# A change to a kernel

A Trainium2 kernel in raw Bass. Each change is traced through the code before it is run; then its result is given, and at the end why.

## The inputs

From the reference program:

~~~python
D_MODEL = 2048
BATCH = 1
SEQ = 256
DEPTH = 1
DEC_BATCH = 8
DEC_SEQ = 4
PAST_LEN = 2048
PAGE_SIZE = 128
MIX_A = D_MODEL // 2
MIX_B = D_MODEL - MIX_A
A_HEAD = 64
A_HEADS = MIX_A // A_HEAD
A_DECAY_RANK = 64
A_ICL_RANK = 64
A_GATE_RANK = 128
A_GN_EPS = A_HEAD * 1e-5
B_HEADS = 4
B_DV = MIX_B // B_HEADS
B_DQK = B_DV // 2
B_CONV = 4
B_CHUNK = 64
PEER_HEADS = 8
PEER_NKEYS = 128
PEER_NEXP = PEER_NKEYS * PEER_NKEYS
PEER_DKEY = 256
PEER_TOPK = 16
PEER_BLOCK = 128
NORM_EPS = 1e-6
A_SHIFT_COLS = 3 * MIX_A + A_DECAY_RANK + A_ICL_RANK + A_GATE_RANK
B_QK_COLS = 2 * B_HEADS * B_DQK
B_REST_COLS = 2 * MIX_B + 2 * B_HEADS
N_IN = A_SHIFT_COLS + B_QK_COLS + B_REST_COLS
A_SPLITS = (MIX_A, 2 * MIX_A, 3 * MIX_A, 3 * MIX_A + A_DECAY_RANK, 3 * MIX_A + A_DECAY_RANK + A_ICL_RANK)
B_SPLITS = (MIX_B, 2 * MIX_B, 2 * MIX_B + B_HEADS)
kernel_name = 'hybrid_rwkv7_mlstm_peer_step'
~~~

The reference program's inputs, by name, type and shape:

~~~text
x_prompt: float32 [1, 256, 2048]
x_sample: float32 [8, 4, 2048]
c_prompt: float32 [1, 2048]
c_sample: float32 [8, 2048]
state_rwkv_shift: float32 [1, 8, 3328]
state_rwkv_wkv: float32 [1, 8, 16, 64, 64]
state_mlstm_conv: float32 [1, 8, 3, 1024]
state_mlstm_C: float32 [1, 8, 4, 128, 256]
state_mlstm_n: float32 [1, 8, 4, 128]
state_mlstm_m: float32 [1, 8, 4]
w_ada: float32 [1, 2048, 12288]
b_ada: float32 [1, 12288]
norm_mix_g: float32 [1, 2048]
w_in: float32 [1, 2048, 6408]
a_mu: float32 [1, 3328]
a_w0: float32 [1, 1024]
a_w2: float32 [1, 64, 1024]
a_a0: float32 [1, 1024]
a_a2: float32 [1, 64, 1024]
a_g2: float32 [1, 128, 1024]
a_kk: float32 [1, 1024]
a_ka: float32 [1, 1024]
a_rk: float32 [1, 16, 64]
a_lnw: float32 [1, 1024]
a_lnb: float32 [1, 1024]
b_conv_w: float32 [1, 4, 1024]
b_conv_b: float32 [1, 1024]
b_ig_bias: float32 [1, 4]
b_fg_bias: float32 [1, 4]
b_norm_g: float32 [1, 1024]
w_out: float32 [1, 2048, 2048]
norm_ffn_g: float32 [1, 2048]
peer_wq: float32 [1, 2048, 2048]
peer_keys: float32 [1, 2, 8, 128, 128]
peer_u: float32 [1, 16384, 2048]
peer_v: float32 [1, 16384, 2048]
w_ada_final: float32 [2048, 4096]
b_ada_final: float32 [4096]
norm_final_g: float32 [2048]
~~~

## The kernel

This version passes the check below. Parts that the changes do not touch are left out, as marked.

~~~python
import math
from contextlib import ExitStack
import numpy as np
import concourse.bass as bass
from concourse import mybir
F32 = mybir.dt.float32
F32R = mybir.dt.float32r
U32 = mybir.dt.uint32
ALU = mybir.AluOpType
ACT = mybir.ActivationFunctionType
AX = mybir.AxisListType
P = 128
D = 2048
KT = D // P
TP, NB, TS = 256, 8, 4
SM = NB * TS
N = TP + SM
NS = NB + 1
MIX = D // 2
MT = MIX // P
AH, AHD = 16, 64
SHIFT = 3 * MIX + 256
AT = SHIFT // P
# ... lines 24 to 32 left out
    at, out = 0, {}
# ... lines 34 to 38 left out
LEVELS = 6
# ... lines 40 to 42 left out
PRM, PRM_N = columns([
# ... lines 44 to 46 left out
ARENA = 53208
RING_SLOTS = 4
M_CST0 = 0
M_MODS = M_CST0 + CST0_N
# ... lines 51 to 54 left out
M_SILC = M_CST1 + (CST1_N + 7) // 8 * 8
AUX, AUX_N = columns([("n0", NB * BH), ("m0", NB), ("conv", MT * NB * 3), ("shift", AT * NB), ("wg", KT * 36),
                      ("w2", MIX), ("a2", MIX), ("g2", MIX)])
M_AUX = M_SILC + KT * 32
# ... lines 59 to 61 left out
M_Q = M_H + KT * N
# ... lines 63 to 80 left out
def constants():
# ... lines 82 to 84 left out
        at, n = cols[name]
# ... lines 86 to 115 left out
    at, n = CST1["sel"]
# ... lines 117 to 122 left out
    fold = np.zeros((P, 4 * NS))
# ... lines 124 to 136 left out
def build(nc, T):
    ctx = ExitStack()
    with ctx:
        kept = ctx.enter_context(nc.sbuf_tensor("kept", [P, M_BASE], F32))
        staged = ctx.enter_context(nc.sbuf_tensor("staged", [P, ARENA - M_BASE], F32))
        ps = [ctx.enter_context(nc.psum_tensor(f"bank{i}", [P, 512], F32)) for i in range(8)]
        sems = {}
        def S(name):
            if name not in sems:
                sems[name] = ctx.enter_context(nc.semaphore(name))
            return sems[name]
        def words(at, *dims, rows=P, first=0):
            mem, at = (kept, at) if at < M_BASE else (staged, at - M_BASE)
            v = mem[first:first + rows, at:at + math.prod(dims)]
            if len(dims) > 1:
                names = "abcd"[:len(dims)]
                v = v.rearrange(f"p ({' '.join(names)}) -> p {' '.join(names)}", **dict(zip(names[1:], dims[1:])))
            return v
        def cst0(name, rows=P):
            return words(M_CST0 + CST0[name][0], CST0[name][1], rows=rows)
        def cst1(name, *dims, rows=P):
            return words(M_CST1 + CST1[name][0], *(dims or (CST1[name][1],)), rows=rows)
        def prm(name, i=None, n=1, rows=P, first=0):
            at, size = PRM[name]
            return words(M_PRM + at + (i or 0), n if i is not None else size, rows=rows, first=first)
        def aux(name, *dims, rows=P):
            return words(M_AUX + AUX[name][0], *(dims or (AUX[name][1],)), rows=rows)
        def over(v, axis, n):
            v = v.unsqueeze(axis)
            return v.broadcast_to([n if i == axis else d for i, d in enumerate(v.shape)])
        ident, ones, iota = cst0("ident"), cst0("ones"), cst0("iota")
        blk = cst1("blk")
        mods = words(M_MODS, 8, KT, NS)
        SH_A, SC_A, G_A, SH_C, SC_C, G_C, SH_F, SC_F = range(8)
# ... lines 171 to 176 stand in the diff
        xsq = words(M_Q + KT * N, KT, N)
        rms = words(M_Q + 2 * KT * N, 2, N)
        gain = words(M_Q + 2 * KT * N + 2 * N, KT, NS)
        craw = words(M_Q + 2 * KT * N + 2 * N + KT * NS, KT, NS)
        csig = words(M_Q + 2 * KT * N + 2 * N + 2 * KT * NS, KT, NS)
        q0 = M_Q
        ZQW = TP + 3 + NB * 7
        ZQS = ZQW + 5
        zq = words(q0, 2, ZQS)
# ... lines 186 to 197 left out
        ZXW = TP + 1 + NB * 5
        zx = words(q4, 2, ZXW + 1)
        zd = words(q4 + 2 * (ZXW + 1), 2, ZXW + 1)
        q5 = M_Q + (q4 + 4 * (ZXW + 1) - M_Q + 7) // 8 * 8
# ... lines 202 to 224 left out
        za = ARENA - (2 * MT + 2) * N
# ... lines 226 to 316 left out
        def parts(name, at, *dims):
            t = nc.alloc_sbuf_tensor_at(name, [P, math.prod(dims)], F32R, offset=base + 4 * at)[:, :]
            if len(dims) > 1:
                names = "abcd"[:len(dims)]
                t = t.rearrange(f"p ({' '.join(names)}) -> p {' '.join(names)}", **dict(zip(names[1:], dims[1:])))
            return t
        ring_lo = parts("ring_lo", M_RING, RING_SLOTS, D)
        hi_front = [parts("hi_front0", q5, D), parts("hi_front1", M_ADAS, D)]
# ... lines 325 to 331 stand in the diff
        def samp(v):
            names = " ".join("xyz"[:len(v.shape) - 2])
            return v[..., TP:N].rearrange(f"p {names} (b t) -> p {names} b t", t=TS)
        ADA_TILES, Z_TILES = KT, 2 * AT - 2
# ... lines 336 to 342 stand in the diff
        segments = [("u", 0), ("u", 1), ("v", 0), ("u", 2), ("v", 1), ("u", 3), ("v", 2), ("v", 3)]
        n_end = n_p + len(segments) * SEG
        landed = [S(f"slot{i}_landed") for i in range(RING_SLOTS)]
# ... lines 346 to 379 left out
        def t_sums(it, level, q, e):
            last = level == LEVELS - 1
            return (4 * (LEVELS - 2) + 2) * it + 4 * (level - 1) + (q if last else 2 * q + e) + 1
# ... lines 383 to 385 left out
        GRAMS, MASKS, X_SUMS = 8 * PAIRS, LEVELS * PAIRS, 2 * LEVELS * PAIRS
# ... lines 387 to 399 stand in the diff
        def _(sp):
            def load(n, src, i=0, wait=True):
                if wait:
                    sp.wait_ge(used, i * RING_SLOTS + (n - RING_SLOTS + 1))
                sp.dma_start(ring[n % RING_SLOTS], src).then_inc(landed[n % RING_SLOTS], 16)
            def ada(j):
                part = ada_order[j]
                w, at = (T["w_ada"], part * D) if part < 6 else (T["w_adaf"], (part - 6) * D)
                for b in range(4):
                    for q in range(4):
                        n = ada_tile(j, b) + q
                        src = w[q * 512:(q + 1) * 512, at + b * 512:at + (b + 1) * 512]
                        if n >= RING_SLOTS:
                            sp.wait_ge(used, n - RING_SLOTS + 1)
                        sp.dma_start(ring[n % RING_SLOTS].rearrange("p (k c) -> p k c", k=4),
                                     src.rearrange("(k p) c -> p k c", p=P)).then_inc(landed[n % RING_SLOTS], 16)
            def tiles(n, src, count, at=0):
                with sp.Fori(0, count // RING_SLOTS) as i:
                    for j in range(RING_SLOTS):
                        load(n + j, src[bass.ds(i * RING_SLOTS + (at + j), 1)].rearrange("o p c -> (o p) c"), i)
            def load_gates(q, i, slot):
# ... lines 421 to 433 stand in the diff
            v_dram = T["peer_v"].rearrange("(a b) d -> b a d", b=NK)
            for s, (what, q) in enumerate(segments):
                n0 = n_p + s * SEG
                if s == 3:
                    for slot in range(2):
                        sp.wait_ge(S(f"gates_stored{slot}"), 16 * (2 * GATE_BODIES + 1))
# ... lines 440 to 448 left out
                else:
                    for half in range(2):
                        with sp.Fori(0, SEG // 16) as i:
                            for j in range(8):
# ... lines 453 to 455 left out
                                sp.wait_ge(used, i * 8 + (n - RING_SLOTS + 1))
# ... lines 457 to 460 left out
            sp.wait_ge(S("y_done"), 1)
            for b in range(4):
                sp.wait_ge(S("y_done_act"), 2 * b + 2)
                sp.wait_ge(S("y_done_pool"), 2 * b + 2)
                sp.dma_start(T["y"][:, 4 * b:4 * b + 4], yn[:, 4 * b:4 * b + 4]).then_inc(S("y_stored"), 16)
            sp.wait_ge(S("y_stored"), 64)
        @block.gpsimd
        def _(pool):
            for name, count in (("z_free", 2), ("zq_free", 2), ("zx_free", 2), ("out_free", 2), ("q_free", 2),
                                ("hot_done", 3), ("gelu_done", 4), ("gates_copied", 3), ("gates_stored0", 16),
                                ("gates_stored1", 16), ("g_mul", 3), ("x1_squared", 1), ("gates_applied", 2)):
                pool.sem_inc(S(name), count)
            def store_c(h):
                pool.wait_ge(S("upd_used"), (h + 1) * NS)
                pool.dma_start(T["c_s"][h], cring[:, h % 2]).then_inc(S(f"c_stored{h % 2}"), 16)
                pool.dma_start(T["c_p"][h], c_out[:, h % 2]).then_inc(S(f"cp_stored{h % 2}"), 16)
            def lo(n, i=0):
                for c in range(2):
                    cols = slice(c * D // 2, (c + 1) * D // 2)
                    pool.wait_ge(S("hi_ready"), i * 8 + (2 * dense_index(n) + c + 1))
                    pool.tensor_tensor(ring_lo[:, n % RING_SLOTS, cols], ring[n % RING_SLOTS][:, cols],
                                       hi_slot(n)[:, cols].bitcast(F32), ALU.subtract).then_inc(S("lo_ready"), 1)
# ... lines 483 to 507 left out
            for p in range(PAIRS):
# ... lines 509 to 524 left out
                if p == 0:
                    pool.wait_ge(S("rk_made"), 2)
                    pool.tensor_tensor(k, k, over(prm("rk"), 2, N), ALU.mult).then_inc(S("rk_ready"), 1)
            pool.wait_ge(S("y_sum"), CH - 2)
            pool.dma_start(wkv_s, T["wkv0"]).then_inc(S("wkv_landed"), 16)
# ... lines 530 to 534 left out
            pool.tensor_tensor(vm, over(vtok_s2, 2, NB), over(over(cst1("seq"), 1, 4), 3, AHD), ALU.mult).then_inc(S("vm_ready"), 1)
            pool.wait_ge(S("state_step"), CH)
            pool.dma_start(T["wkv_p"], state).then_inc(S("wkv_stored"), 16)
            pool.wait_ge(S("wkv_new"), MT)
            pool.dma_start(T["wkv_s"], wkv_s).then_inc(S("wkv_stored"), 16)
            pool.wait_ge(S("wkv_stored"), 32)
            pool.wait_ge(S("gated"), MT)
            pool.dma_start(x1, T["x"]).then_inc(S("reloaded"), 16)
            pool.dma_start(keys, T["keys"]).then_inc(S("reloaded"), 16)
# ... lines 544 to 549 left out
            for kt in H2_POOL:
                h2_kt = h2[:, kt, 0:TP]
                pool.wait_ge(S("xn_ready"), xn_made(kt))
                pool.tensor_scalar(h2_kt, h2_kt, mods[:, SH_C, kt, 0:1], None, ALU.add).then_inc(S("pool_shift"), 1)
# ... lines 554 to 566 left out
        def _(pe):
            def matmul(out, lhsT, rhs, start=True, stop=True):
                return pe.matmul(out, lhsT, rhs, start=start, stop=stop)
            def turn(out, in_):
                return pe.transpose(out, in_, ident[0:in_.shape[0], 0:in_.shape[0]])
            def norm_sum(sq, first, bank, parts, step=0):
                for kt in range(parts):
                    if kt == 0 or step:
                        pe.wait_ge(S("squares"), first + kt * step)
                    mm = matmul(ps[bank][:, 0:N], ones, sq[:, kt, :], kt == 0, kt == parts - 1)
# ... lines 577 to 584 stand in the diff
            def ada_step(j, quarter, q):
# ... lines 586 to 593 stand in the diff
                for i in range(4):
                    for g in range(4):
                        mm = matmul(out[32 * g:32 * g + 32, 0:P], silc[:, 4 * q + i, :],
# ... lines 597 to 615 stand in the diff
                        if kt % 4 == 0:
                            pe.wait_ge(S("act_split"), SPLIT_BASE["h2"] + 1 + sum(t < kt + 4 for t in H2_DVE))
                            pe.wait_ge(S("pool_split"), sum(t < kt + 4 for t in H2_POOL))
                    elif split and kt % SPLITS[split][0] == 0:
                        pe.wait_ge(S("act_split"), SPLIT_BASE[split] + SPLITS[split][1] * (kt // SPLITS[split][0] + 1))
                    cols = slice(kt * P, (kt + 1) * P)
                    for e, (w, a) in enumerate(((w_hi, hi), (w_hi, lo), (w_lo, hi))):
                        mm = matmul(ps[bank][:, 0:N], w[:, cols], a[:, kt, :], kt == 0 and e == 0,
                                    kt == KT - 1 and e == 2)
                mm.then_inc(used, 1)
            def turn_picks(b):
                w = P if b < 2 else SM
# ... lines 628 to 634 stand in the diff
            norm_sum(xsq, 1, 0, KT)
            def shift_turn(b):
                pe.wait_ge(S("ada_copied"), 4 + b + 1)
                if b:
                    pe.wait_ge(S("mods_raw"), 1 + b)
                matmul(ps[3][:, b * 4 * NS:(b + 1) * 4 * NS], adas[:, b * P:(b + 1) * P], cst1("fold")
                       ).then_inc(S("ada_turned"), 1)
# ... lines 642 to 652 left out
                    if b and q == 3:
                        gate_part(b - 1)
# ... lines 655 to 668 stand in the diff
            pe.wait_ge(S("exp_done"), 2)
            for u in range(2 * BH):
# ... lines 671 to 673 left out
                matmul(ps[2 + u % 2][:, 0:N], cst1("sel", BH, P, rows=BH)[:, h, :],
# ... lines 675 to 677 left out
            pe.wait_ge(S("z_free"), 52)
# ... lines 679 to 705 left out
            for h in range(BH):
# ... lines 707 to 732 left out
                for u in range(NS):
# ... lines 734 to 737 left out
                        mm = matmul(out, kwm[:, u, :], vtok_s[:, h, :])
                    else:
# ... lines 740 to 747 stand in the diff
                pe.wait_ge(S("hsq_ready"), h + 1)
                pe.wait_ge(S("upd_used"), h * NS + NS - 1)
# ... lines 750 to 756 stand in the diff
            for f in range(MT):
                for q, w in enumerate((aux("w2"), aux("a2"))):
# ... lines 759 to 769 left out
            for i, f in enumerate(HEAD_ORDER):
                if i >= 4:
                    pe.wait_ge(S("kk_done"), i - 3)
                matmul(ps[head_bank(f)][:, 0:N], cst1("sel")[head_rows(f), (f % 4) * P:(f % 4 + 1) * P],
                       words(M_AUX, N, rows=8, first=head_rows(f).start)).then_inc(S("kk_spread"), 1)
# ... lines 775 to 777 left out
            for p in range(PAIRS):
# ... lines 779 to 824 left out
                for i in range(LEVELS):
# ... lines 826 to 840 left out
                    for q in range(2):
                        if i:
                            pe.wait_ge(S("x_copied"), x_copies(p, i, q))
# ... lines 844 to 850 stand in the diff
                    for h in range(4 * g, 4 * g + 4):
# ... lines 852 to 1084 left out
            def v_tile(n, i, first, last, taken, gelus=None):
# ... lines 1086 to 1092 left out
                for dt, e in turns:
# ... lines 1094 to 1099 left out
                    cols = slice((e * 8 + dt) * P, (e * 8 + dt + 1) * P)
# ... lines 1101 to 1133 left out
        def _(act):
# ... lines 1135 to 1138 left out
            def copy(out, in_):
                return act.activation(out, in_, ACT.Copy)
            def root(out, in_, scale, bias):
                return act.activation(out, in_, ACT.Sqrt, bias=bias, scale=scale)
            def norm_root(roots, c, bank):
                act.wait_ge(S("square_sum"), c)
                root(roots[:, 0, :], ps[bank][:, 0:N], 1.0 / D, eps).then_inc(S("norm_root"), 1)
            def ada_take(j, quarter):
                act.wait_ge(used, ada_tile(j, quarter) + 4)
                copy(adas[:, quarter * P:(quarter + 1) * P], ada_bank(j, quarter)[:, 0:P]).then_inc(S("ada_copied"), 1)
            def ada_store(j):
# ... lines 1150 to 1165 stand in the diff
                    act.wait_ge(used, i * 4 + (n - 1))
                for c in range(2):
                    cols = slice(c * D // 2, (c + 1) * D // 2)
                    copy(hi_slot(n)[:, cols], ring[n % RING_SLOTS][:, cols]).then_inc(S("hi_ready"), 1)
            def split_hi(src, dst, half, name):
                copy(dst[:, half * 8:(half + 1) * 8], src[:, half * 8:(half + 1) * 8]).then_inc(S("act_hi"), 1)
            act.dma_start(craw, T["c"]).then_inc(S("cond_in"), 16)
            act.dma_start(words(M_PRM, PRM_N), T["prm"]).then_inc(S("const_in"), 16)
            act.dma_start(words(M_CST0, CST0_N), T["cst0"]).then_inc(S("const_in"), 16)
            act.dma_start(words(M_CST1, CST1_N), T["cst1"]).then_inc(S("const_in"), 16)
            for half in range(2):
                act.dma_start(xT[:, half * 8:(half + 1) * 8], T["x"][:, half * 8:(half + 1) * 8]).then_inc(S("const_in"), 16)
# ... lines 1178 to 1183 left out
            activate(csig, craw, ACT.Sigmoid).then_inc(S("cond_sig"), 1)
# ... lines 1185 to 1192 left out
            copy(wg_hi, aux("wg", KT, 36)).then_inc(S("act_hi"), 1)
            for b in range(4):
                if b == 3:
                    hi(n_z)
                if b == 0:
                    ada_store(0)
                ada_take(1, b)
                kts = slice(4 * b, 4 * b + 4)
# ... lines 1201 to 1218 stand in the diff
                    copy(zq[:, j % 2, 3:TP + 3], ps[j % 2][:, 0:TP])
                    copy(zqs[:, j % 2, :, 3:7], ps[j % 2][:, TP:N].rearrange("p (b t) -> p b t", t=TS)).then_inc(S("z_free"), 1)
                    copy(zqs[:, j % 2, :, 0:3],
                         conv0[:, bass.ds(i * 4 + j, 1)].rearrange("p o b t -> p (o b) t")).then_inc(S("zq_full"), 1)
                    act.wait_ge(S("conv_ready"), i * 4 + (j + 1))
# ... lines 1224 to 1234 stand in the diff
                             ACT.Sigmoid).then_inc(S("z_free"), 1)
            act.wait_ge(S("exp_arg"), 1)
# ... lines 1237 to 1243 left out
            shift0 = aux("shift", AT, NB)
            def take_z(i, j, n):
                act.wait_ge(used, i * 4 + (n_z + 24 + n + 1))
                if n < 24:
                    hi(n_z + 24 + n + 2, i)
                act.wait_ge(S("zx_free"), i * 4 + (n + 1))
                copy(zx[:, j % 2, 1:TP + 1], ps[j % 2][:, 0:TP])
# ... lines 1251 to 1257 stand in the diff
                take_z(0, j, 24 + j)
            act.wait_ge(S("zx_free"), AT + 2)
            activate(low[0:64, 0, :], low[0:64, 0, :], ACT.Tanh)
            activate(low[:, 1, :], low[:, 1, :], ACT.Sigmoid).then_inc(S("low_ready"), 1)
            for u in range(2 * BH):
                act.wait_ge(S("bc_ready"), u + 1)
                copy(bc[:, u // BH, u % BH, :], ps[2 + u % 2][:, 0:N]).then_inc(S("bc_done"), 1)
# ... lines 1265 to 1273 left out
            for h in range(BH):
                act.wait_ge(S("num_used"), h + 1)
# ... lines 1276 to 1287 stand in the diff
            act.wait_ge(S("c_new"), BH)
            for f in range(MT):
                for q, dst, bias in ((0, sig, "w0"), (1, B, "a0")):
                    act.wait_ge(S("low_sum"), 2 * f + q + 1)
                    activate(dst[:, f, :], ps[2 * q + f % 2][:, 0:N], ACT.Sigmoid, bias=prm(bias, f)).then_inc(S("low_used"), 1)
            act.wait_ge(S("kk_sum"), 1)
            root(headed, ps[4][64:128, 0:N], 1.0, prm("zero", 0, rows=64, first=64)).then_inc(S("kk_root"), 1)
# ... lines 1295 to 1310 left out
            for p in range(PAIRS):
                for u, dst in enumerate((vtok2, ktok2, G, AV)):
                    for half in range(2):
# ... lines 1314 to 1317 left out
                        copy(out, ps[4 + half][:, :].rearrange("p (h x) -> p h x", h=8)).then_inc(S("tok_done"), 1)
# ... lines 1319 to 1322 left out
                for half in range(2):
                    act.wait_ge(S("akv_ready"), 2 * p + half + 1)
# ... lines 1325 to 1331 stand in the diff
                        copy(X[:, 8 * q:8 * q + 8].rearrange("p h t -> p (h t)"), ps[q][:, :]).then_inc(S("x_copied"), 1)
                    if p == 1 and i >= 2:
                        for e in range(2):
# ... lines 1335 to 1341 stand in the diff
                    copy(PU[:, 4 * g:4 * g + 4].rearrange("p h e x -> p (h e x)"), ps[g][:, :]).then_inc(S("pu_act"), 1)
# ... lines 1343 to 1356 left out
            copy(ktok_s2.rearrange("p h x -> p (h x)"), ps[1][:, 0:256]).then_inc(S("tok_done"), 1)
            act.wait_ge(S("x_sum"), X_SUMS + 2)
            copy(X_s.rearrange("p h t -> p (h t)"), ps[0][:, 0:4 * SM]).then_inc(S("x_copied"), 1)
# ... lines 1360 to 1365 left out
            copy(SA_s.rearrange("p h i -> p (h i)"), ps[1][:, 0:256]).then_inc(S("sa_copied"), 1)
# ... lines 1367 to 1376 left out
            for f in range(MT):
# ... lines 1378 to 1382 left out
                root(hrt[:, f % 2, :], ps[f % 2][:, 0:N], 1.0 / AHD, prm("gneps", 0)).then_inc(S("var_root"), 1)
# ... lines 1384 to 1391 left out
            with act.Fori(0, KT // 4) as i:
                for j in range(4):
                    act.wait_ge(used, i * 4 + (n_wo + j + 1))
                    act.wait_ge(S("out_free"), i * 4 + (j + 3))
                    activate(x1sq[:, 1 + j % 2, :], x1[:, bass.ds(i * 4 + j, 1)].rearrange("p o n -> p (o n)"), ACT.Square
                             ).then_inc(S("x1_squared"), 1)
                    hi(n_wo + j + 2, i)
# ... lines 1399 to 1405 stand in the diff
                    copy(h2_hi[:, kt, 0:TP], h2[:, kt, 0:TP]).then_inc(S("act_hi"), 1)
                else:
                    act.wait_ge(S("xn_ready"), xn_made(kt))
                    activate(h2_hi[:, kt, 0:TP], h2[:, kt, 0:TP], ACT.Identity, bias=mods[:, SH_C, kt, 0:1]
                             ).then_inc(S("act_hi"), 1)
            with act.Fori(0, KT // 4) as i:
                for j in range(4):
                    act.wait_ge(used, i * 4 + (n_q + j + 1))
                    hi(n_q + j + 2, i)
                    copy(qT[:, bass.ds(i * 4 + j, 1)].rearrange("p o n -> p (o n)"), ps[j % 2][:, 0:N]).then_inc(S("q_free"), 1)
# ... lines 1416 to 1488 left out
        def _(dve):
# ... lines 1490 to 1497 left out
            def add_bias(first, count):
                m = mods[:, first:first + count].rearrange("p m k s -> p (m k) s")
                link(tt(m, m, over(prm("bada", first * KT, count * KT), 2, NS), ALU.add))
            def split_lo(src, hi, dst, name):
                for half in range(2):
                    kts = slice(half * 8, (half + 1) * 8)
                    dve.wait_ge(S("act_hi"), HI_BASE[name] + half + 1)
                    if name == "h":
                        dve.wait_ge(S("gates_ready"), half + 1)
# ... lines 1507 to 1513 stand in the diff
            tt(wg_lo, aux("wg", KT, 36), wg_hi.bitcast(F32), ALU.subtract).then_inc(S("act_split"), 1)
            dve.wait_ge(S("mods_raw"), 1)
            add_bias(SC_A, 1)
            link(stt(out=gain, in0=mods[:, SC_A], scalar=1.0, in1=over(prm("gmix"), 2, NS), op0=ALU.add, op1=ALU.mult))
# ... lines 1518 to 1520 left out
            hs = samp(hT)
            link(tt(hT[:, :, TP:N], xT[:, :, TP:N], over(rms[:, 1, TP:N], 1, KT), ALU.mult))
            link(tt(hs, hs, over(gain[:, :, 1:], 3, TS), ALU.mult))
            for b in range(4):
# ... lines 1525 to 1533 stand in the diff
                        in1=h_hi[:, kt, 0:TP].bitcast(F32), op0=ALU.add, op1=ALU.subtract).then_inc(S("act_split"), 1)
# ... lines 1535 to 1544 stand in the diff
                    n = 4 * is_k + j
                    dve.wait_ge(S("zq_free"), n + 2)
                    dve.wait_ge(S("zq_full"), n + 1)
                    z = zq[:, j % 2]
                    wcol = [prm("convw", tap * MT + n) for tap in range(CONV)]
                    dve.tensor_copy(cvo[:, n], z[:, TP:TP + 7 * NS].rearrange("p (b t) -> p b t", t=7)[:, :, 0:3])
                    link(ts(conv[:, 0, 0:CW], z[:, 0:CW], wcol[0], prm("convb", n), ALU.mult, ALU.add))
# ... lines 1552 to 1579 left out
            dve.tensor_copy(mo, row["m"][:, TP - 1:N:TS]).then_inc(S("exp_arg"), 1)
# ... lines 1581 to 1778 left out
            for hp in range(2):
                tt(G_s[:, :, :, hp, :], ps[hp][:, 0:256].rearrange("p (q f x) -> p q f x", q=2, f=2),
                   over(over(cst1("sboth"), 1, 2), 1, 2), ALU.mult).then_inc(S("gram_done"), 1)
# ... lines 1782 to 1801 left out
            tt(SAm, over(SA_s, 2, NB), over(over(cst1("seq"), 1, 4), 3, AHD), ALU.mult).then_inc(S("sam_ready"), 1)
# ... lines 1803 to 1814 left out
            for f in range(MT):
# ... lines 1816 to 1819 left out
                link(stt(out=y, in0=y, scalar=prm("lnb", f), in1=k[:, f, :], op0=ALU.add, op1=ALU.add))
                dve.wait_ge(S("gate_sum"), f + 1)
                tt(y, ps[2 + f % 2][:, 0:N], y, ALU.mult).then_inc(S("gated"), 1)
            def gated_add(src, dst, gate, gate_s):
                own = src[:, TP:N].rearrange("p (b t) -> p b t", t=TS)
                link(tt(own, own, over(gate_s, 2, TS), ALU.mult))
                stt(out=dst[:, 0:TP], in0=src[:, 0:TP], scalar=gate, in1=dst[:, 0:TP], op0=ALU.mult, op1=ALU.add)
# ... lines 1827 to 1833 stand in the diff
            dve.memset(x1sq[:, 2], 0.0)
            link(dve.memset(sums, 0.0))
            link(stt(out=gain2, in0=mods[:, SC_C], scalar=1.0, in1=over(prm("gffn"), 2, NS), op0=ALU.add, op1=ALU.mult))
            base = chain.n
            with dve.Fori(0, KT // 4) as i:
                chain.n = i * 4 + base
                for j in range(4):
# ... lines 1841 to 1843 left out
                    dve.wait_ge(used, i * 4 + (n_wo + j + 1))
# ... lines 1845 to 1851 left out
            h2s = samp(h2)
# ... lines 1853 to 1855 left out
            def h2_low(kt):
                dve.wait_ge(S("act_hi"), h2_high(kt))
                stt(out=h2_lo[:, kt, 0:TP], in0=h2[:, kt, 0:TP], scalar=mods[:, SH_C, kt, 0:1],
# ... lines 1859 to 1862 left out
            lows = list(H2_DVE)
            for at, kt in enumerate(XN_ORDER):
# ... lines 1865 to 1871 stand in the diff
                    dve.wait_ge(S("act_hi"), HI_BASE["h2"] + 3)
                    tt(h2_lo[:, :, TP:N], h2[:, :, TP:N], h2_hi[:, :, TP:N].bitcast(F32), ALU.subtract
# ... lines 1874 to 1962 left out
            def v_acts(s, q):
# ... lines 1964 to 1966 left out
                for half in range(2):
# ... lines 1968 to 1996 left out
                    for dt in range(8):
                        k_ = 16 * q + 8 * half + dt
# ... lines 1999 to 2051 left out
def kernel(x_prompt, x_sample, c_prompt, c_sample, state_rwkv_shift, state_rwkv_wkv, state_mlstm_conv,
# ... lines 2053 to 2061 left out
    prm = np.zeros((P, PRM_N), f)
    def vec(name, a):
        at, n = PRM[name]
# ... lines 2065 to 2070 left out
    at = PRM["gatebias"][0]
# ... lines 2072 to 2088 left out
        "w_ada": A(w_ada)[0], "w_adaf": A(w_ada_final), "w_in": tiled(w_in0[:, 0:6400]), "w_g": w_g.reshape(P, -1),
# ... lines 2090 to 2101 left out
    arrays, T = {}, {}
    for name, a in ins.items():
        arrays[f"in_{name}"] = np.ascontiguousarray(a)
        T[name] = nc.dram_tensor(f"in_{name}", a.shape, F32, kind="ExternalInput").ap()
    for name, shape in OUTS.items():
        T[name] = nc.dram_tensor(f"out_{name}", shape, F32, kind="ExternalOutput").ap()
# ... lines 2108 to 2121 left out
~~~

## The check

Each version is built for the chip and then run in the instruction-level simulator with its race detector on. The run must end, and the outputs must be finite and agree with the reference within bounds. A version can fail by a data race, a semaphore race, a deadlock, NaN or inf, wrong values, a read of memory that it has not written, or a refusal by the build. The simulator fills memory that was never written with NaN and refuses most reads of bytes that still belong to an earlier tile. The race detector takes semaphore waits and drains, with what follows from them, as order. Queue order serves between TensorE's matmuls and transposes, except in the row-tile case below; on another engine it does not order a compute instruction's write after an earlier compute instruction's read, whatever the distance. It also counts as data races, when nothing orders them, two engines on one PSUM bank and 32-partition quadrant, reads included; two matmuls from different row tiles of one tiling mode into one bank and quadrant; and two Pool instructions in which different Q7 cores both read or both write the same 16 partitions, the cores being counted from each operand's start partition. A wait on an engine's compute instruction covers its earlier compute instructions. Most reads of SBUF or PSUM bytes last written under another tensor's name are refused, padding included.

## Change 1, to the kernel above

~~~diff
--- before.py
+++ after.py
@@ -171,6 +171,7 @@
         ring = [words(M_RING + i * D, D) for i in range(RING_SLOTS)]
         silc = words(M_SILC, KT, 32)
         adas = words(M_ADAS, D)
+        early_row = words(M_AUX + AUX["wg"][0], P)
         ymix = words(M_YMIX, KT, N)
         hT = words(M_H, KT, N)
         xT = words(M_Q, KT, N)
@@ -325,7 +326,10 @@
         hi_peer = parts("hi_peer", M_HI2, 2, D)
         h_hi, h_lo = parts("h_hi", q5 + D, KT, N), parts("h_lo", M_H, KT, N)
         assert q5 + D + KT * N <= za
-        wg_hi, wg_lo = parts("wg_hi", za, KT, 36), parts("wg_lo", za + KT * 36, KT, 36)
+        early = [words(q5 + D + KT * N + b * D, D) for b in range(2)]
+        assert (q5 + D + KT * N) % 8 == 0 and q5 + D + KT * N + 2 * D <= za + MT * N
+        wg_at = za + MT * N
+        wg_hi, wg_lo = parts("wg_hi", wg_at, KT, 36), parts("wg_lo", wg_at + KT * 36, KT, 36)
         y_hi, y_lo = parts("y_hi", m_yhi, KT, N), parts("y_lo", M_YMIX, KT, N)
         h2_hi, h2_lo = parts("h2_hi", M_H2HI, KT, N), parts("h2_lo", M_H2, KT, N)
         act_hi, act_lo = parts("act_hi", M_VACT, 2, 2, N), parts("act_lo", M_VACT + 4 * N, 2, 2, N)
@@ -336,7 +340,7 @@
         n_ada0 = 0
         n_z = n_ada0 + 2 * ADA_TILES
         n_ada1 = n_z + 50
-        n_wo = n_ada1 + 6 * ADA_TILES
+        n_wo = n_ada1 + 4 * ADA_TILES
         n_q = n_wo + KT
         n_p = n_q + KT
         SEG = QUARTER
@@ -387,13 +391,16 @@
         X_COPIES, T_SUMS = 2 * (LEVELS - 1) * PAIRS, (4 * (LEVELS - 2) + 2) * PAIRS
         ada_order = [SC_A, SH_A, G_A, SH_C, SC_C, G_C, SH_F, SC_F]
         def ada_tile(j, quarter):
-            return (n_ada0 + j * KT if j < 2 else n_ada1 + (j - 2) * KT) + 4 * quarter
+            return (n_ada0 + j * KT if j < 2 else n_ada1 + (j - 4) * KT) + 4 * quarter
         def ada_bank(j, quarter):
             return ps[4 + quarter] if j < 2 else ps[6 + quarter % 2]
         def turn_bank(j):
             return ps[1] if j < 2 else ps[7]
         def parts_turned(j):
-            return j + 4 if j else 1
+            return j + 10 if j else 1
+        def parts_stored(j):
+            return j + 3 if j else 1
+        EARLY_BODIES = 8
         ada_places = []
         block = ctx.enter_context(nc.Block())
         @block.sync
@@ -421,13 +428,42 @@
                 sp.wait_ge(S("gates_applied"), i * 2 + (8 * (q - 1) + slot + 1))
                 at = bass.ds(i * (2 * CHUNK * QUARTER) + slot * CHUNK * QUARTER, CHUNK * QUARTER)
                 sp.dma_start(gates_in[slot], gates_dram[q - 1][:, at]).then_inc(S(f"gates_in{slot}"), 16)
+            def load_z(j, at, i=0):
+                src = T["w_in"][at] if isinstance(i, int) else T["w_in"][bass.ds(i * 4 + at, 1)].rearrange("o p c -> (o p) c")
+                load(n_z + j, src, i)
+            def load_early(q, body, i=0):
+                at = G_A * D + body * 512
+                cols = slice(at, at + 512) if isinstance(i, int) else bass.ds(i * 512 + at, 512)
+                if q >= 2 or body or not isinstance(i, int):
+                    sp.wait_ge(S("early_used"), i * 4 + (4 * body + q - 1))
+                sp.dma_start(early[q % 2].rearrange("p (k c) -> p k c", k=4),
+                             T["w_ada"][q * 512:(q + 1) * 512, cols].rearrange("(k p) c -> p k c", p=P)
+                             ).then_inc(S(f"early{q % 2}_landed"), 16)
+            def load_body(z_j, z_at, body, last=False, i=0):
+                load_early(2, body, i)
+                load_z(z_j, z_at, i)
+                load_early(3, body, i)
+                load_z(z_j + 1, z_at + 1, i)
+                if not last:
+                    load_early(0, body + 1, i)
+                    load_early(1, body + 1, i)
+                load_z(z_j + 2, z_at + 2, i)
+                load_z(z_j + 3, z_at + 3, i)
             for j in range(2):
                 ada(j)
-            tiles(n_z, T["w_in"], 24, AT)
-            tiles(n_z + 24, T["w_in"], 24)
+            for j in range(4):
+                load_z(j, AT + j)
+            for q in range(2):
+                load_early(q, 0)
+            with sp.Fori(0, 5) as i:
+                load_body(4, AT + 4, 0, i=i)
+            with sp.Fori(0, 2) as i:
+                load_body(24, 0, 5, i=i)
+            load_body(32, 8, 7, last=True)
+            tiles(n_z + 36, T["w_in"], 12, 12)
             for j in range(2):
-                load(n_z + 48 + j, T["w_in"][24 + j])
-            for j in range(2, 8):
+                load_z(48 + j, 24 + j)
+            for j in range(4, 8):
                 ada(j)
             tiles(n_wo, T["w_out"], KT)
             tiles(n_q, T["w_q"], KT)
@@ -577,8 +613,7 @@
                 mm.then_inc(S("square_sum"), 1)
             def ada_turn(j):
                 pe.wait_ge(S("ada_copied"), 4 * (j + 1))
-                if j > 2:
-                    pe.wait_ge(S("mods_raw"), parts_turned(j - 1))
+                pe.wait_ge(S("mods_raw"), parts_stored(j - 1))
                 for b in range(4):
                     mm = matmul(turn_bank(j)[:, b * 4 * NS:(b + 1) * 4 * NS], adas[:, b * P:(b + 1) * P], cst1("fold"))
                 mm.then_inc(S("ada_turned"), 1)
@@ -586,8 +621,8 @@
                 nth = 4 * j + quarter
                 if q == 0 and j:
                     pe.wait_ge(S("ada_copied"), nth - 3 if j == 1 else nth - 1)
-                if q == 0 and j > 2 and quarter == 1:
-                    pe.wait_ge(S("mods_raw"), parts_turned(j - 1))
+                if q == 0 and j >= 4 and quarter == 1:
+                    pe.wait_ge(S("mods_raw"), parts_stored(j - 1))
                 out = ada_bank(j, quarter)
                 n = ada_tile(j, quarter) + q
                 arrived(pe, n)
@@ -597,19 +632,34 @@
                                     ring[n % RING_SLOTS][:, i * 512 + g * P:i * 512 + (g + 1) * P],
                                     q == i == 0, q == i == 3)
                 mm.then_inc(used, 1)
-                if quarter == 0 and j > 0 and j != 2 and q == 3:
+                if quarter == 0 and j > 4 and q == 3:
                     ada_turn(j - 1)
             def ada_quarter(j, quarter):
                 for q in range(4):
                     ada_step(j, quarter, q)
-            pending = [(j, quarter, q) for j in range(2, 8) for quarter in range(4) for q in range(4)]
+            pending = [(j, quarter, q) for j in range(4, 8) for quarter in range(4) for q in range(4)]
+            def early_step(i, q):
+                pe.wait_ge(S(f"early{q % 2}_landed"), i * 32 + 16 * (q // 2 + 1))
+                if q == 0:
+                    pe.wait_ge(S("ada_copied"), i + 8)
+                for k_ in range(4):
+                    for g in range(4):
+                        mm = matmul(ps[6][32 * g:32 * g + 32, 0:P], silc[:, 4 * q + k_, :],
+                                    early[q % 2][:, k_ * 512 + g * P:k_ * 512 + (g + 1) * P],
+                                    q == k_ == 0, q == k_ == 3)
+                mm.then_inc(S("early_used"), 1)
+            def early_turn(i):
+                pe.wait_ge(S("ada_copied"), i + 9)
+                matmul(ps[7][:, bass.ds(i * (4 * NS), 4 * NS)], early_row, cst1("fold")).then_inc(S("ada_turned"), 1)
             def ada_more(count):
                 ada_places.append(count)
                 for _ in range(min(count, len(pending))):
                     ada_step(*pending.pop(0))
-            def dense(n, hi, lo, i, bank, split=None):
+            def dense(n, hi, lo, i, bank, split=None, middle=None):
                 w_hi, w_lo = hi_slot(n), ring_lo[:, n % RING_SLOTS]
                 for kt in range(KT):
+                    if kt == 8 and middle is not None:
+                        early_step(i, middle)
                     if kt % 8 == 0:
                         pe.wait_ge(S("lo_ready"), i * 8 + (2 * dense_index(n) + kt // 8 + 1))
                     if split == "h2":
@@ -628,7 +678,7 @@
                 for q in range(3):
                     mm = turn(ps[4 + b][:, q * P:q * P + w], pick[0:w, b, q, :])
                 mm.then_inc(S("picks_turned"), 1)
-            pe.wait_ge(S("cond_ready"), 1)
+            pe.wait_ge(S("inputs_ready"), 1)
             for q in range(4):
                 ada_quarter(0, q)
             pe.wait_ge(S("const_in"), 80)
@@ -655,14 +705,17 @@
             shift_turn(3)
             gate_part(3).then_inc(S("gates_ready"), 1)
             pe.wait_ge(S("mods_raw"), 1)
-            with pe.Fori(0, 6) as i:
+            with pe.Fori(0, EARLY_BODIES) as i:
                 for j in range(4):
                     pe.wait_ge(S("z_free"), i * 4 + (j + 1))
-                    dense(n_z + j, h_hi, h_lo, i, j % 2, "h")
-            with pe.Fori(0, 6) as i:
+                    dense(n_z + j, h_hi, h_lo, i, j % 2, "h", {0: 0, 2: 3}.get(j))
+                    if j < 2:
+                        early_step(i, j + 1)
+                early_turn(i)
+            with pe.Fori(0, 4) as i:
                 for j in range(4):
-                    pe.wait_ge(S("z_free"), i * 4 + (24 + j + 1))
-                    dense(n_z + 24 + j, h_hi, h_lo, i, j % 2, "h")
+                    pe.wait_ge(S("z_free"), i * 4 + (32 + j + 1))
+                    dense(n_z + 32 + j, h_hi, h_lo, i, j % 2, "h")
             for j in range(2):
                 pe.wait_ge(S("z_free"), 48 + j + 1)
                 dense(n_z + 48 + j, h_hi, h_lo, 0, j % 2, "h")
@@ -740,8 +793,6 @@
                         matmul(out, ktok[:, 0, h, :], vtok[:, 0, h, :], True, False)
                         mm = matmul(out, ktok[:, 1, h, :], vtok[:, 1, h, :], False, True)
                     mm.then_inc(S("upd_ready"), 1)
-                    if u in (1, 4):
-                        ada_more(2 if u == 1 else 1)
                 if h + 1 < BH:
                     scores(h + 1)
                 ada_more(1)
@@ -750,7 +801,7 @@
                 for i in range(2):
                     mm = matmul(ps[5][:, 0:N], ones, hsq[:, i, :], i == 0, i == 1)
                 mm.then_inc(S("ms_ready"), 1)
-                ada_more(3)
+                ada_more(1)
             ada_more(3)
             pe.wait_ge(S("low_ready"), 1)
             pe.wait_ge(S("ms_root"), BH)
@@ -844,7 +895,6 @@
                             if i < LEVELS - 1:
                                 times(2 + q, q, Tt, X).then_inc(S("t_sum"), 1)
                             times(q, q, X, Tt).then_inc(S("t_sum"), 1)
-                    ada_more(1)
                 pe.wait_ge(S("t_added"), T_ADDS * (p + 1))
                 pe.wait_ge(S("akv_done"), 2 * (p + 1))
                 for g in range(4):
@@ -1150,16 +1200,20 @@
                 act.wait_ge(S("ada_turned"), parts_turned(j))
                 copy(mods[:, ada_order[j]].rearrange("p k s -> p (k s)"),
                      turn_bank(j)[:, 0:KT * NS]).then_inc(S("mods_raw"), 1)
-            pending = [(j, q) for j in range(2, 8) for q in range(4)]
+            pending = [(j, q) for j in range(4, 8) for q in range(4)]
             ada_steps = [0]
             def ada_more(count):
                 assert ada_places[len(ada_steps) - 1] == count
-                ada_steps.append(min(ada_steps[-1] + count, 96))
-                while 24 - len(pending) < ada_steps[-1] // 4:
+                ada_steps.append(min(ada_steps[-1] + count, 64))
+                while 16 - len(pending) < ada_steps[-1] // 4:
                     j, q = pending.pop(0)
-                    if q == 0 and j > 2:
+                    if q == 0 and j > 4:
                         ada_store(j - 1)
                     ada_take(j, q)
+            def early_take(i, first):
+                act.wait_ge(S("early_used"), i * 4 + 4 * (first + 1))
+                act.wait_ge(S("ada_turned"), i + (first + 5))
+                copy(early_row, ps[6][:, 0:P]).then_inc(S("ada_copied"), 1)
             def hi(n, i=0):
                 act.wait_ge(landed[n % RING_SLOTS], (i + (n // RING_SLOTS + 1)) * 16)
                 if n >= n_z + 2:
@@ -1201,18 +1255,20 @@
                 act.wait_ge(S("ada_turned"), 2 + b)
                 copy(mods[:, SH_A, kts].rearrange("p k s -> p (k s)"),
                      ps[3][:, b * 4 * NS:(b + 1) * 4 * NS]).then_inc(S("mods_raw"), 1)
-                act.wait_ge(S("h_ready"), 2 * b + 1)
+                act.wait_ge(S("inputs_ready"), 1 + 2 * b + 1)
                 for kt in range(4 * b, 4 * b + 4):
                     activate(h_hi[:, kt, 0:TP], hT[:, kt, 0:TP], ACT.Identity, bias=mods[:, SH_A, kt, 0:1]
                              ).then_inc(S("act_hi"), 1)
-                act.wait_ge(S("h_ready"), 2 * b + 2)
+                act.wait_ge(S("inputs_ready"), 1 + 2 * b + 2)
                 copy(h_hi[:, kts, TP:N], hT[:, kts, TP:N]).then_inc(S("act_hi"), 1)
             hi(n_z + 1)
             zqs = zq[:, :, TP + 3:ZQW].rearrange("p s (b t) -> p s b t", t=7)
             conv0 = aux("conv", MT, NB, 3)
-            act.wait_ge(S("pads_ready"), 2)
+            act.wait_ge(S("inputs_ready"), 11)
             with act.Fori(0, 2) as i:
                 for j in range(4):
+                    if j == 3:
+                        early_take(i, 0)
                     act.wait_ge(used, i * 4 + (n_z + j + 1))
                     hi(n_z + j + 2, i)
                     act.wait_ge(S("zq_free"), i * 4 + (j + 1))
@@ -1224,11 +1280,15 @@
                     activate(conv[:, 1, 0:TP + 56], conv[:, 0, 0:TP + 56], ACT.Sigmoid).then_inc(S("sig_ready"), 1)
             with act.Fori(0, 2) as i:
                 for j in range(4):
+                    if j == 3:
+                        early_take(i, 2)
                     act.wait_ge(used, i * 4 + (n_z + 8 + j + 1))
                     hi(n_z + 8 + j + 2, i)
                     copy(bv[:, bass.ds(i * 4 + j, 1)].rearrange("p o n -> p (o n)"), ps[j % 2][:, 0:N]).then_inc(S("z_free"), 1)
             with act.Fori(0, 2) as i:
                 for j in range(4):
+                    if j == 3:
+                        early_take(i, 4)
                     act.wait_ge(used, i * 4 + (n_z + 16 + j + 1))
                     hi(n_z + 16 + j + 2, i)
                     activate(ymix[:, bass.ds(i * 4 + (MT + j), 1)].rearrange("p o n -> p (o n)"), ps[j % 2][:, 0:N],
@@ -1251,7 +1311,14 @@
                 copy(zxs[:, j % 2, :, 1:5], ps[j % 2][:, TP:N].rearrange("p (b t) -> p b t", t=TS)).then_inc(S("z_free"), 1)
                 src = shift0[:, n] if isinstance(i, int) else shift0[:, bass.ds(i * 4 + n, 1)].rearrange("p o b -> p (o b)")
                 copy(zxs[:, j % 2, :, 0], src).then_inc(S("zx_full"), 1)
-            with act.Fori(0, 6) as i:
+            with act.Fori(0, 2) as i:
+                for j in range(4):
+                    if j == 3:
+                        early_take(i, 6)
+                    take_z(i, j, j)
+            act.wait_ge(S("ada_turned"), 13)
+            copy(mods[:, G_A:G_A + 2].rearrange("p m k s -> p (m k s)"), ps[7][:, 0:2 * KT * NS]).then_inc(S("mods_raw"), 1)
+            with act.Fori(2, 6) as i:
                 for j in range(4):
                     take_z(i, j, j)
             for j in range(2):
@@ -1276,12 +1343,10 @@
                 activate(hsq, hh, ACT.Square).then_inc(S("hsq_ready"), 1)
                 if h + 1 < BH:
                     decays(h + 1)
-                ada_more(2)
-                ada_more(1)
                 ada_more(1)
                 act.wait_ge(S("ms_ready"), h + 1)
                 root(rec[:, 1, :], ps[5][:, 0:N], 1.0 / DV, eps).then_inc(S("ms_root"), 1)
-                ada_more(3)
+                ada_more(1)
             ada_more(3)
             act.wait_ge(S("c_stored0"), 32)
             act.wait_ge(S("small_stored"), 48)
@@ -1325,7 +1390,6 @@
                     copy(AV[:, 8 * half:8 * half + 8, 1], ps[4 + half][:, :].rearrange("p (h x) -> p h x", h=8)
                          ).then_inc(S("akv_done"), 1)
                 ada_more(1)
-                ada_more(1)
                 for i in range(1, LEVELS):
                     for q in range(2):
                         act.wait_ge(S("x_sum"), x_sums(p, i, q))
@@ -1335,7 +1399,6 @@
                             f = 2 * (i - 2) + e
                             act.wait_ge(S("rk_sum"), f + 1)
                             copy(k[:, f, :], ps[4 + e][:, 0:N]).then_inc(S("rk_taken"), 1)
-                    ada_more(1)
                     ada_more(1)
                 for g in range(2):
                     act.wait_ge(S("pu_ready"), 4 * p + g + 1)
@@ -1399,7 +1462,7 @@
             norm_root(rms2, 2, 2)
             for at, kt in enumerate(HI_ORDER):
                 if at == 2:
-                    act.wait_ge(S("h_ready"), 9)
+                    act.wait_ge(S("inputs_ready"), 12)
                     copy(h2_hi[:, :, TP:N], h2[:, :, TP:N]).then_inc(S("act_hi"), 1)
                 if kt in H2_POOL:
                     act.wait_ge(S("pool_shift"), H2_POOL.index(kt) + 1)
@@ -1507,7 +1570,7 @@
                     tt(dst[:, kts], src[:, kts], hi[:, kts].bitcast(F32), ALU.subtract).then_inc(S("act_split"), 1)
             dve.wait_ge(S("cond_sig"), 1)
             link(dve.memset(silc, 0.0))
-            tt(silc[:, :, 0:NS], craw, csig, ALU.mult).then_inc(S("cond_ready"), 1)
+            tt(silc[:, :, 0:NS], craw, csig, ALU.mult).then_inc(S("inputs_ready"), 1)
             dve.wait_ge(S("norm_root"), 1)
             link(dve.reciprocal(rms[:, 1, :], rms[:, 0, :]))
             dve.wait_ge(S("act_hi"), 1)
@@ -1525,9 +1588,9 @@
                 kts = slice(4 * b, 4 * b + 4)
                 m = mods[:, SH_A, kts]
                 dve.wait_ge(S("mods_raw"), 2 + b)
-                tt(m, m, over(prm("bada", SH_A * KT + 4 * b, 4), 2, NS), ALU.add).then_inc(S("h_ready"), 1)
-                dve.wait_ge(S("h_ready"), 2 * b + 1)
-                tt(hs[:, kts], hs[:, kts], over(mods[:, SH_A, kts, 1:], 3, TS), ALU.add).then_inc(S("h_ready"), 1)
+                tt(m, m, over(prm("bada", SH_A * KT + 4 * b, 4), 2, NS), ALU.add).then_inc(S("inputs_ready"), 1)
+                dve.wait_ge(S("inputs_ready"), 1 + 2 * b + 1)
+                tt(hs[:, kts], hs[:, kts], over(mods[:, SH_A, kts, 1:], 3, TS), ALU.add).then_inc(S("inputs_ready"), 1)
                 for kt in range(4 * b, 4 * b + 4):
                     dve.wait_ge(S("act_hi"), HI_BASE["h"] + 5 * b + kt % 4 + 1)
                     stt(out=h_lo[:, kt, 0:TP], in0=hT[:, kt, 0:TP], scalar=mods[:, SH_A, kt, 0:1],
@@ -1535,10 +1598,10 @@
                 dve.wait_ge(S("act_hi"), HI_BASE["h"] + 5 * b + 5)
                 tt(h_lo[:, kts, TP:N], hT[:, kts, TP:N], h_hi[:, kts, TP:N].bitcast(F32), ALU.subtract
                    ).then_inc(S("act_split"), 1)
-            dve.memset(zq, 0.0).then_inc(S("pads_ready"), 1)
-            dve.memset(zx, 0.0).then_inc(S("pads_ready"), 1)
+            dve.memset(zq, 0.0).then_inc(S("inputs_ready"), 1)
+            dve.memset(zx, 0.0).then_inc(S("inputs_ready"), 1)
             CW = TP + 56
-            dve.wait_ge(S("pads_ready"), 2)
+            dve.wait_ge(S("inputs_ready"), 11)
             for is_k in range(2):
                 scale = 1.0 if is_k == 0 else DQK ** -0.5
                 for j in range(4):
@@ -1827,7 +1890,7 @@
                 return tt(dst[:, TP:N], src[:, TP:N], dst[:, TP:N], ALU.add)
             dve.wait_ge(S("gated"), MT)
             split_lo(ymix, y_hi, y_lo, "y")
-            dve.wait_ge(S("mods_raw"), parts_turned(7))
+            dve.wait_ge(S("mods_raw"), parts_stored(7))
             add_bias(2, 6)
             dve.wait_ge(S("reloaded"), 32)
             sums = x1sq[:, 0]
@@ -1865,7 +1928,7 @@
                 h2_row(kt)
                 if at == 1:
                     link(tt(h2[:, :, TP:N], h2[:, :, TP:N], over(ps[3][:, TP:N], 1, KT), ALU.mult))
-                    tt(h2s, h2s, over(mods[:, SH_C, :, 1:], 3, TS), ALU.add).then_inc(S("h_ready"), 1)
+                    tt(h2s, h2s, over(mods[:, SH_C, :, 1:], 3, TS), ALU.add).then_inc(S("inputs_ready"), 1)
                 if at % 2 and at > 1:
                     h2_low(lows.pop(0))
                 if at == 5:
~~~

### Trace

1. Hunks in order.
- `early_row`: 128 words over the `wg` part of `M_AUX`.
- `early`: two D-word staged buffers after `h_lo`/`h_hi`; `wg_hi`, `wg_lo` move to `za + MT * N`.
- `n_wo`: 32 ring tiles fewer; `ada_tile` for j >= 4 starts at `n_ada1`.
- `parts_turned` becomes j + 10, new `parts_stored` j + 3 (both 1 for j = 0), `EARLY_BODIES` 8.
- sync: `load_early`, `load_body`, new semaphores `early0_landed`, `early1_landed`, `early_used`.
- PE: `ada_turn` waits `mods_raw` always; `ada_step` calls `ada_turn(j - 1)` only for `j > 4`; `early_step` (ps[6]), `early_turn` (ps[7]); z loops become 8 + 4 bodies; some `ada_more` calls go.
- ACT: `early_take` (ps[6] to `early_row`), one copy of ps[7] into mods G_A and SH_C, `ada_more` reduced to match.
- ACT/DVE/PE: `cond_ready`, `h_ready`, `pads_ready` merge into `inputs_ready`.

2. Ring and early loads. Step s = 4*body + q uses buffer q % 2, last read by step s - 2, finished when `early_used` is s - 1. The wait is `i * 4 + (4 * body + q - 1)`, the same. Body 0, q = 2 waits 1; body 6 (i = 5 equivalent, loaded as body 5 with i = 1), q = 2 waits 4 + 21 = 25 = 26 - 1. Landed counts: two loads per parity per body, so body i, q = 2 needs 32i + 32, which `i * 32 + 16 * (q // 2 + 1)` gives. Because a reload waits for the consumer, each early semaphore has one DMA in flight. The DMA page's hazard of two flights sharing one semaphore does not arise.

3. Is the z order preserved? Tiles 0-3 take AT..AT+3, five bodies take 4..23 from AT+4, two take 24..31 from 0, one takes 32..35 from 8, then `tiles(n_z + 36, ..., 12, 12)`, then 48 and 49 from 24 and 25. All 50 are covered in order. Columns G_A*D + 512*body for bodies 0..7 span parts 2 and 3, which are G_A and SH_C. These agree.

4. `inputs_ready`. All increments are on DVE: cond 1, eight in the b loop (9), two memsets (11), h2 (12). ACT waits 1 + 2b + 1, 1 + 2b + 2, 11, 12; DVE waits 1 + 2b + 1 and 11. PE waits 1. The numbers fit.

5. `ada_turned` bookkeeping. Among the waits on it after the change: `ada_store(0)` waits `parts_turned(0)` = 1; the b loop waits `2 + b`; `early_take` with i = 0, first = 0 waits 5; the ps[7] copy waits 13; `ada_store(4)` waits 14. That budget is 1 (part 0) + 4 (`shift_turn`) + 8 (`early_turn`) + 1. Question: who posts the first one?

6. In the passing code, the call is `if quarter == 0 and j > 0 and j != 2 and q == 3: ada_turn(j - 1)`. With j = 1, quarter 0, q = 3 it runs `ada_turn(0)`, the turn of SC_A into `turn_bank(0)` = ps[1]. The old `parts_turned(2)` = 6 = 1 + 4 + 1 confirms that exactly one increment came before the four shift turns and that no other line posts it. The new test is `j > 4`, so j = 1 no longer calls it.

7. Could left-out lines call `ada_turn(0)`? Lines 642 to 652 are hidden, and hold the j = 1 steps beside the visible `if b and q == 3: gate_part(b-1)`. They are the same in both versions. `nth - 3 if j == 1` shows that `ada_step` is run for j = 1. If the hidden lines also turned part 0, the passing version would have posted two and its later counts would be off by one. No added line makes up for the lost call: the only new turn is `early_turn`, after the `mods_raw` wait for 1.

8. Even a surviving `ada_turn(0)` would not start. It now runs `pe.wait_ge(S("mods_raw"), parts_stored(j - 1))` unguarded, and `parts_stored(-1)` is -1 + 3 = 2, since -1 is truthy. The first `mods_raw` comes from `ada_store(0)`, which itself needs that turn. This supports the reading that the edited function was meant for j >= 4 only.

9. Following the run. ACT enters `for b in range(4)`; at b = 0 it issues `ada_store(0)`, whose `act.wait_ge(S("ada_turned"), parts_turned(j))` asks for 1. `ada_take(1, b)` comes after it on the same queue. PE finishes the part 0 quarters and the j = 1 steps it can start. The only other posters of `ada_turned` are `shift_turn(b)`, `early_turn` and later `ada_turn`s. `shift_turn(0)` waits `ada_copied >= 4 + 0 + 1` = 5. The first four `ada_copied` come from part 0 takes and the fifth from `ada_take(1, 0)`, which is behind ACT's blocked wait. ACT waits for PE, PE waits for ACT.

10. Others behind it: DVE waits `mods_raw >= 1` before `add_bias(SC_A, 1)`; PE's z loops wait `mods_raw` 1; sync stops at ring tiles for want of `used`. Nothing outside the pair can post `ada_turned`; the pool's initial `sem_inc` list does not name it.

11. Remaining places. `early_step` q = 0 at body i waits `ada_copied` i + 8, the copy of body i - 1 out of ps[6]; it fits. `early_turn(i)` waits i + 9, after that body's take. Eight turns of 36 columns fill 288 of ps[7]'s 512. `early_row` overlays `wg`, whose DVE read posts `act_split` before the h splits that PE awaits, so the overwrite is ordered. `ada_more` removals match: 2 + 1 per head and 3 to 1 on both sides; six per pair on both sides.

12. Weighing. The early pipeline is consistent in its counts, but it relies on a first `ada_turned` increment that the `j > 4` test removed. The cycle in step 9 does not depend on the schedule and is met near the start, before any early tile is consumed. No race or wrong value can precede it on the printed lines. The forecast is a hang, with the hidden lines 642 to 652 the only doubt.

Verdict before the run: it deadlocks (chance of passing: 5 in 100).

### Result

The version deadlocked.

~~~text
DeadlockException: Deadlock detected!
simulate(): machine quiescent with 65 timeline(s) still parked — deadlock:
  core 0 I-113: parked on SemWait { wait: SyncWait { sync_type: semaphore, id: 104, ant_name: Some("weights_used"), wait_mode: sem_ge_imm, wait_value: Some(22), wait_reg: None }, receive_overhead_ns: 0 }
  core 0 I-14531: parked on SemWait { wait: SyncWait { sync_type: semaphore, id: 168, ant_name: Some("ada_turned"), wait_mode: sem_ge_imm, wait_value: Some(1), wait_reg: None }, receive_overhead_ns: 8 }
  core 0 I-16454: parked on SemWait { wait: SyncWait { sync_type: semaphore, id: 170, ant_name: Some("mods_raw"), wait_mode: sem_ge_imm, wait_value: Some(1), wait_reg: None }, receive_overhead_ns: 7 }
[cut]
~~~

## Trying a fix

Steps 6, 8 and 9 found this: ACT's `ada_turned` >= 1 stays unposted, so DVE parks on `mods_raw` >= 1 and sync on `weights_used` 22. A repair must restore the call of `ada_turn(0)` at j = 1 and exempt it from the `mods_raw` wait.

~~~diff
--- before.py
+++ after.py
@@ -614,5 +614,6 @@
             def ada_turn(j):
                 pe.wait_ge(S("ada_copied"), 4 * (j + 1))
-                pe.wait_ge(S("mods_raw"), parts_stored(j - 1))
+                if j:
+                    pe.wait_ge(S("mods_raw"), parts_stored(j - 1))
                 for b in range(4):
                     mm = matmul(turn_bank(j)[:, b * 4 * NS:(b + 1) * 4 * NS], adas[:, b * P:(b + 1) * P], cst1("fold"))
@@ -633,5 +634,5 @@
                                     q == i == 0, q == i == 3)
                 mm.then_inc(used, 1)
-                if quarter == 0 and j > 4 and q == 3:
+                if quarter == 0 and (j == 1 or j > 4) and q == 3:
                     ada_turn(j - 1)
             def ada_quarter(j, quarter):
~~~

The first turn needs only four `ada_copied` increments again, as in the passing kernel, and posts `ada_turned` 1. Four shift turns and eight early turns then give 13, and part 4 gives 14, matching `parts_turned(4)`. `mods_raw` reaches 6 before that turn. The remaining risk is the early pipeline, which the hang hid: its buffers may overlap something in the left-out layout, and `dense_index` is not printed. The printed counts agree, so a pass is more likely. Chance of passing: 85 in 100.

The patched version passed the check.

The run confirms the restored call and guard together, and that the early pipeline's counts and buffers pass the check, though the patched version was not run on a chip. Neither hunk was tested alone. The patch cures the fault: the first turn posts again, and later turns keep their wait for `mods_raw`. It adds no order beyond the passing kernel's for part 0, and gives up no part of the change; the printed lines show no other place to mend.

## Why change 1 failed

The rule comes from the code: a wait needs an increment that does not itself depend on that wait. Before the change, the test `j > 0 and j != 2` let j = 1 post the first turn, and `if j > 2` kept that turn clear of the `mods_raw` wait. The Trainium skill's page "Debugging Trainium Hangs" lists unsatisfiable semaphore waits as a cause of hangs, so a chip would hang as well (not run).

The trace in hindsight. The forecast of the trace was right, and steps 6 and 9 decided it. Step 2's "i = 5 equivalent" is false: body 6 is trip 1 of the two-trip loop, and i = 6 on PE; its sum 25 holds. Step 8's reading "meant for j >= 4 only" is not borne out: part 0 still needs its turn, and the passing version calls `ada_turn(0)` and guards only the wait. The second fault that step 8 names, `parts_stored(-1)` = 2, is real, and the patched version guards it with `if j:`. Step 7 inferred across left-out lines that no other call existed. The message's unmet wait does not settle that alone, since by step 8 such a call would park on `mods_raw` 2 before it posted. The wait for `weights_used` 22, likely sync's for tile 25, puts the count at 21, past the place of the old call after tile 19; the patched version, which adds the call back there, passes. Which wait held PE after its fifth step of part 1 rests on left-out lines.

To carry over. When parts of a numbered sequence move to a new path and a guard on the old path is narrowed, list every index that the old guard admitted and check that each increment that a remaining wait counts is still posted, on the old path or the new. Evaluate helper formulas at the lowest index too, such as `parts_stored(-1)`.
